# A change to a kernel

A Trainium2 kernel in Tile. Each change is traced through the code before it is run; then its result is given, and at the end why.

## The inputs

From the reference program:

~~~python
D_MODEL = 1024
BATCH = 1
SEQ = 256
DEPTH = 1
DEC_BATCH = 1
DEC_SEQ = 2048
PAST_LEN = 512
GRID_W = 64
N_HEADS = 4
HEAD_DIM = 64
V_DIM = 2 * HEAD_DIM
ATTN_WIDTH = N_HEADS * V_DIM
QK_WIDTH = N_HEADS * 2 * HEAD_DIM
N_FOUR_GROUPS = 4
FOUR_GROUP = 128
FOUR_WIDTH = N_FOUR_GROUPS * FOUR_GROUP
PROJ_WIDTH = 2 * QK_WIDTH + ATTN_WIDTH + FOUR_WIDTH
MIX_WIDTH = ATTN_WIDTH + FOUR_WIDTH
D_FF = 4 * D_MODEL
ROPE_BASE = 10000.0
ROPE_AXIS_DIM = HEAD_DIM // 2
Q_BLOCK = 128
EPS = 1e-6
kernel_name = "hybrid_diffattn_fnet_prefix_dit_step"
_drawn_inputs = setup_inputs
def setup_inputs(seed: int = 0) -> dict:
    key = jax.random.key(seed)
    ks = jax.random.split(key, 24)
    f32 = jnp.float32
    nrm = lambda k, shape, s: (jax.random.normal(k, shape, f32) * s)
    return {
        'x_prompt': nrm(ks[0], (BATCH, SEQ, D_MODEL), 1.0),
        'x_sample': nrm(ks[1], (DEC_BATCH, DEC_SEQ, D_MODEL), 1.0),
        'c': nrm(ks[2], (DEC_BATCH, D_MODEL), 1.0),
        'cache_k': nrm(ks[3], (DEC_BATCH, DEPTH, PAST_LEN, N_HEADS, 2, HEAD_DIM), 1.0),
        'cache_v': nrm(ks[4], (DEC_BATCH, DEPTH, PAST_LEN, N_HEADS, V_DIM), 1.0),
        'c_ctx': nrm(ks[5], (D_MODEL,), 1.0),
        'w_mod': nrm(ks[6], (DEPTH, D_MODEL, 6 * D_MODEL), 0.5 * D_MODEL ** -0.5),
        'b_mod': nrm(ks[7], (DEPTH, 6 * D_MODEL), 0.02),
        'norm1_g': 1.0 + nrm(ks[8], (DEPTH, D_MODEL), 0.02),
        'w_in': nrm(ks[9], (DEPTH, D_MODEL, PROJ_WIDTH), D_MODEL ** -0.5),
        'q_norm_g': 1.0 + nrm(ks[10], (DEPTH, HEAD_DIM), 0.02),
        'k_norm_g': 1.0 + nrm(ks[11], (DEPTH, HEAD_DIM), 0.02),
        'lambda_q1': nrm(ks[12], (DEPTH, HEAD_DIM), 0.1),
        'lambda_k1': nrm(ks[13], (DEPTH, HEAD_DIM), 0.1),
        'lambda_q2': nrm(ks[14], (DEPTH, HEAD_DIM), 0.1),
        'lambda_k2': nrm(ks[15], (DEPTH, HEAD_DIM), 0.1),
        'subln_g': 1.0 + nrm(ks[16], (DEPTH, V_DIM), 0.02),
        'w_four': nrm(ks[17], (DEPTH, N_FOUR_GROUPS, FOUR_GROUP, FOUR_GROUP), FOUR_GROUP ** -0.5),
        'w_out': nrm(ks[18], (DEPTH, MIX_WIDTH, D_MODEL), MIX_WIDTH ** -0.5),
        'norm2_g': 1.0 + nrm(ks[19], (DEPTH, D_MODEL), 0.02),
        'w1': nrm(ks[20], (DEPTH, D_MODEL, D_FF), D_MODEL ** -0.5),
        'w2': nrm(ks[21], (DEPTH, D_FF, D_MODEL), D_FF ** -0.5),
    }
def setup_inputs(seed=0):
    import zlib
    import numpy as np
    out = dict(_drawn_inputs(seed))
    spreads = {}
    factors = {'cache_k': 4.783,
     'cache_v': 4.024,
     'norm1_g': 3.117,
     'q_norm_g': 8.0,
     'k_norm_g': 2.759,
     'lambda_q1': 8.0,
     'lambda_k1': 3.667,
     'lambda_q2': 64.0,
     'lambda_k2': 8.0,
     'subln_g': 23.943,
     'norm2_g': 6.17}
    for name, (base, spread) in spreads.items():
        noise = np.random.default_rng([zlib.crc32(name.encode()), seed]).standard_normal(out[name].shape)
        drawn = base * np.exp(spread * noise) if base else spread * noise
        out[name] = __import__('jax').numpy.asarray(drawn.astype(out[name].dtype))
    for name, factor in factors.items():
        out[name] = (out[name] * factor).astype(out[name].dtype)
    return out
~~~

## The kernel

This version passes the check below. Parts that the changes do not touch are left out, as marked.

~~~python
import functools
import math
from contextlib import ExitStack
import numpy as np
import concourse.bass as bass
import concourse.tile as tile
from concourse import mybir
from concourse.masks import make_identity
F32 = mybir.dt.float32
F32R = mybir.dt.float32r
AF = mybir.ActivationFunctionType
ALU = mybir.AluOpType
# ... lines 13 to 15 left out
P = 128
# ... lines 17 to 20 left out
NT = NP + NS
PAST = 512
H = 4
# ... lines 24 to 27 left out
TSTEP, AVS = 5.2, 6
FULL = (4, 14)
PSCALE = 512 / math.sqrt(256 * 128)
def f32(ap):
    return ap.bitcast(F32)
def body(tc, a, out):
    nc = tc.nc
    ctx = ExitStack()
    with ctx:
# ... lines 37 to 46 left out
        kd = [scratch(f"kd{s}", [H, 2, P, NK[s]]) for s in range(2)]
        vd = [scratch(f"vd{s}", [H, P, NK[s] // P, 2, P]) for s in range(2)]
        qd = [scratch(f"qd{s}", [H, (NS, NP)[s] // 256, P, 2, 2, 256]) for s in range(2)]
        att = [scratch(f"att{i}", [512, 2 * P]) for i in range(NT // 256)]
        rsd = [scratch(f"rs{h}", [NT // 256, 256]) for h in range(H)]
# ... lines 52 to 55 left out
        hop = [[scratch(f"hd{p}_{b}", [P, 4, 384]) for b in range(3)] for p in range(8)]
# ... lines 57 to 110 left out
        def setup_gains(pool, lq):
# ... lines 112 to 119 left out
            nc.vector.tensor_reduce(ls, lq[:, 0:2, :], axis=AX.X, op=ALU.add)
# ... lines 121 to 142 left out
        def mod_group_v(t2, sums, gi, w):
            for s in range(2):
                acc = t2(f"macc{gi}_{s}")
                for k in range(KD):
# ... lines 147 to 149 left out
                    else:
                        nc.vector.scalar_tensor_tensor(acc, wk, sc, acc, op0=ALU.mult, op1=ALU.add)
                nc.vector.tensor_reduce(sums[:, gi % 4, s, :], acc.rearrange("p (c i) -> p c i", i=32), axis=AX.X, op=ALU.add,
                                        apply_transpose=True)
        FIN = {}
# ... lines 155 to 170 left out
        def gate_store(t2, pps, n):
            c0 = (16, 40)[n]
            pr = pps.tile([P, 512], F32, tag="pg", name=f"pgate{n}")
            gr = t2(f"gr{n}")
            nc.tensor.transpose(pr[0:16, 0:P], modc[:, c0:c0 + 8, :].rearrange("p k s -> p (k s)"), ident)
            nc.scalar.copy(gr[0:16, 0:P], pr[0:16, 0:P])
            for s in range(2):
                nc.scalar.dma_start(gates[n][s].rearrange("(k p) -> k p", p=P), gr[s:16:2, 0:P])
# ... lines 179 to 184 left out
        def norm_sq(pool, xt, nm):
# ... lines 186 to 188 left out
            nc.vector.tensor_scalar(ss, ss, 1.0 / D, EPS, op0=ALU.mult, op1=ALU.add)
# ... lines 190 to 194 left out
        def norm(pool, xt, nm, dst=None):
            norm_sq(pool, xt, nm)
            norm_scale(xt, dst)
        def mod_T(pool, pps, xn, scale, shift0, s, nm, bufs=1):
# ... lines 199 to 210 left out
        with ExitStack() as c1:
# ... lines 212 to 240 left out
            def squares(i, m):
# ... lines 242 to 246 left out
                nc.vector.tensor_reduce(ss[:, m * 8:m * 8 + 8], sq.rearrange("p (g d) -> p g d", d=64), axis=AX.X, op=ALU.add)
                c = slice(m * 8, m * 8 + 8)
                nc.vector.tensor_scalar(ss[:, c], ss[:, c], 1.0 / 64, EPS, op0=ALU.mult, op1=ALU.add)
# ... lines 250 to 294 left out
            def head_T(src, nm):
                pt = pp.tile([P, 4, P], F32, tag="pt", name=f"pt{nm}")
                for h in range(H):
# ... lines 298 to 302 left out
                return [f32(x).rearrange("p (h t) -> p h t", h=H) for x in (hi, lo)]
# ... lines 304 to 325 left out
            def v_split(s, kt, src, nm):
# ... lines 327 to 329 left out
                for x, t in enumerate((hi, lo)):
                    nc.sync.dma_start(vd[s][:, :, kt, x, :].rearrange("h p e -> p h e"), f32(t).rearrange("p (h e) -> p h e", h=H))
# ... lines 332 to 384 left out
            with tc.manual_schedule():
                with tc.tile_pool(name="p0r", bufs=3) as rows, tc.tile_pool(name="p0m", bufs=KD - 3, side="right") as more:
# ... lines 387 to 400 left out
                    for k in range(KD):
                        for gi, w in enumerate((512, 512, 256)):
                            nc.tensor.matmul(pr[gi][0:2, :w], cols[:, k:k + 9:8], wm[k][:, gi * 512:gi * 512 + w], start=(k == 0), stop=(k == KD - 1))
                        for s in range(2):
# ... lines 405 to 407 left out
                            else:
                                nc.vector.scalar_tensor_tensor(acc[s], wk, sc, acc[s], op0=ALU.mult, op1=ALU.add)
# ... lines 410 to 419 left out
                with tc.tile_pool(name="p0h", bufs=6, reuse_waits="tile") as halves:
# ... lines 421 to 440 left out
                    for s in range(2):
                        nc.vector.tensor_reduce(sums[:, s, :], acc[s].rearrange("p (c i) -> p c i", i=32), axis=AX.X, op=ALU.add,
# ... lines 443 to 459 left out
                    def h_first(b):
                        for k in range(4 * b, 4 * b + 4):
                            sc, sh, dst = scale1[:, k, 1:2], modc[:, k, 1:2], h0[b][:, k % 4, :]
                            if k in (2, 3):
                                nc.vector.tensor_scalar(dst, at0(k), sc, sh, op0=ALU.mult, op1=ALU.add)
# ... lines 465 to 634 left out
        with ExitStack() as c2:
# ... lines 636 to 724 left out
            REV = {}
            def reverse(n, t):
                d, T = DD[n], n // P // 2
                REV[n, t] = ps = pp.tile([P, 512], F32, tag="y", name=f"rev{n}_{t}", bufs=3)
                nc.tensor.matmul(ps, jm, d[2 * T - 1 - t], start=True, stop=t == 0)
                if t:
                    nc.tensor.matmul(ps, k0, d[2 * T - t], start=False, stop=True)
            def even_odd(n, t):
                if (n, t) not in REV:
                    reverse(n, t)
                d, T, ps = DD[n], n // P // 2, REV.pop((n, t))
# ... lines 736 to 738 left out
                if t == 0:
                    V.tensor_copy(o[0:1, :], d[T][0:1, :])
# ... lines 741 to 756 left out
            def after(*at_):
                for fn, *args in AFTER.get(at_, ()):
                    fn(*args)
            def head_T2(m, pt):
                for h in range(H):
                    nc.tensor.transpose(pt[:, h * P:h * P + P], qko[m][:, h * P:h * P + P], ident)
                return [f32(x).rearrange("p (h t) -> p h t", h=H) for x in split(pt, f"qkT{LAST}_{m}")]
# ... lines 764 to 838 left out
        with ExitStack() as c3_:
            aks = [kv_even.enter_context(tc.tile_pool(name="a_ke", bufs=1, side="right", reuse_waits="tile")),
                   c3_.enter_context(tc.tile_pool(name="a_ko", bufs=1, side="right", reuse_waits="tile"))]
            at = c3_.enter_context(tc.tile_pool(name="a_t", bufs=2, reuse_waits="tile"))
# ... lines 843 to 846 left out
            pS = c3_.enter_context(tc.tile_pool(name="a_ps", bufs=5, space=PSUM, reuse_waits="tile"))
# ... lines 848 to 879 left out
            class Group:
                def __init__(self, hd, g):
                    self.hd, self.g, self.nm = hd, g, f"{hd.nm}_{g}"
# ... lines 883 to 886 left out
                    self.edge = 20 * g - 1 if hd.h == hd.s == 0 and g < 2 else None
                    self.last = hd.h == H - 1 and g == NS // 256 - 1
                    self.drain = hd.h == H - 1 and g == NS // 256 - 2
                def qload(self):
                    self.Q = at.tile([P, 2, 2, 256], F32R, tag="Q", name=f"Q{self.nm}", bufs=3)
                    nc.sync.dma_start(f32(self.Q), qd[self.hd.s][self.hd.h, self.g])
                    if self.nm == "s0_0":
                        shift(at, 128, "a")
                    self.op = aks[0] if self.last else at
# ... lines 896 to 905 left out
                    return (pS if tag == "S" else pT).tile([P, 512], F32, tag=tag, name=nm)
                def fill(self, j, m, b):
                    if m == 0 and b == 0:
                        nm = f"{self.nm}_{j}"
                        self.mx[j] = at.tile([P, 2, 8], F32, tag="mx", name=f"mx{nm}", bufs=4)
                        self.sm[j] = at.tile([P, 2, 8], F32, tag="smx", name=f"sm{nm}", bufs=4)
                        self.tot[j] = at.tile([P, 4], F32, tag="tot", name=f"tot{nm}", bufs=4)
                    w = min(512, self.hd.nk - b * 512)
                    S = self.bank(f"S{self.nm}_{j}_{m}_{b}", "S")
                    for x in range(2):
                        nc.tensor.matmul(S[:, :w], self.Q[:, x, m, j * P:j * P + P], self.hd.KS[m][:, b * 512:b * 512 + w],
                                         start=(x == 0), stop=(x == 1))
                    self.S[j, m, b] = S[:, :w]
                def rowmax(self, j, m, b):
                    nc.vector.tensor_reduce(self.mx[j][:, m, b:b + 1], self.S[j, m, b], axis=AX.X, op=ALU.max)
                def comb(self, j, m):
                    nc.vector.tensor_reduce(self.mx[j][:, m, 6:7], self.mx[j][:, m, 0:self.hd.nbk], axis=AX.X, op=ALU.max, negate=True)
                def exp(self, j, m, b):
                    nk, nm = self.hd.nk, f"{self.nm}_{j}"
                    c0 = b * 512
                    S = self.S.pop((j, m, b))
                    w = S.shape[1]
                    if m == 0:
                        if b == 0:
                            self.p0[j] = ap.tile([P, nk], F32, tag="P0", name=f"P0{nm}")
                        dst = self.p0[j][:, c0:c0 + w]
                    else:
                        x = int(c0 >= PCUT)
                        if (j, x) not in self.p1:
                            self.p1[j, x] = at.tile([P, min(nk, (PCUT, 2560 - PCUT)[x])], F32, tag=f"P1{x}_{self.hd.s}", name=f"P1{nm}_{x}")
                        dst = self.p1[j, x][:, c0 - x * PCUT:c0 - x * PCUT + w]
                    nc.scalar.activation(dst, S, AF.Exp, bias=self.mx[j][:, m, 6:7], accum_out=self.sm[j][:, m, b:b + 1])
                def combine(self, j):
                    nk, tot = self.hd.nk, self.tot[j]
                    nc.vector.tensor_reduce(tot[:, 0:2], self.sm[j][:, :, 0:self.hd.nbk], axis=AX.X, op=ALU.add)
                    nc.vector.reciprocal(tot[:, 2:3], tot[:, 1:2])
                    nc.gpsimd.tensor_scalar(tot[:, 3:4], tot[:, 0:1], tot[:, 2:3], nlam, op0=ALU.mult, op1=ALU.mult)
                    nc.gpsimd.tensor_scalar(self.s0e[:, j:j + 1], tot[:, 0:1], tot[:, 0:1], EPS, op0=ALU.mult, op1=ALU.mult)
                    for x in range(2):
                        lo, hi = (512 if j and self.last else 0, PCUT)[x], min(nk, (PCUT, 2560)[x])
                        if hi <= lo:
                            continue
                        p = self.p1[j, x][:, lo - x * PCUT:hi - x * PCUT]
                        d = self.p0[j][:, lo:hi]
                        nc.gpsimd.tensor_scalar(p, p, tot[:, 3:4], 0.0, op0=ALU.mult, op1=ALU.add)
                        nc.gpsimd.tensor_add(d, d, p)
                def combine_v(self, j):
                    d = self.p0[j][:, 0:512]
                    nc.vector.scalar_tensor_tensor(d, self.p1[j, 0][:, 0:512], self.tot[j][:, 3:4], d, op0=ALU.mult, op1=ALU.add)
                def tr(self, kb):
                    if not kb:
                        self.edge = -1 if self.last else None
                    if self.drain and kb == 10:
                        self.edge = -1
                    pt = self.bank(f"pt{self.nm}_{kb}", "pt")
                    for t in range(2):
                        for j in range(2):
                            c = (t * 2 + j) * P
                            nc.tensor.transpose(pt[:, c:c + P], self.p0[j][:, (kb + t) * P:(kb + t + 1) * P], ident)
                    self.pt[kb] = pt
                def ah(self, kb):
                    full = kb in self.hd.vf
                    t = at.tile([P, 512], F32 if full else F32R, tag="af" if full else "ah", name=f"ah{self.nm}_{kb}", bufs=2 if full else 4)
                    (nc.vector.tensor_copy if self.drain and kb == FULL[0] else nc.scalar.copy)(t, self.pt[kb])
                    self.A[kb] = [t]
                def al(self, kb):
                    t = at.tile([P, 512], F32R, tag="al", name=f"al{self.nm}_{kb}", bufs=4)
                    nc.vector.tensor_sub(t, self.pt[kb], f32(self.A[kb][0]))
                    self.A[kb].append(t)
                def mul(self, kb):
                    if self.po is None:
                        self.po = PRO()
                    A = self.A.pop(kb)
                    for t in range(2):
                        c = slice(t * 256, t * 256 + 256)
                        first = self.nmul == 0
                        self.nmul += 1
                        last = self.nmul == self.hd.nkt
                        if len(A) == 1:
                            x = P if kb in self.half and not t else 0
                            nc.tensor.matmul(self.po[:, x:256], self.hd.vf[kb][:, t, :], A[0][:, t * 256 + x:t * 256 + 256], start=first, stop=last)
                        else:
                            mm3(self.po[:, 0:256], self.hd.V[:, kb + t, 0, :], self.hd.V[:, kb + t, 1, :], A[0][:, c], A[1][:, c], first, last)
                def mul_part(self, kb):
                    self.half.append(kb)
                    nc.tensor.matmul(self.po[:, 0:P], self.hd.vf[kb][:, 0, :], self.A[kb][0][:, 0:P], start=False, stop=False)
                def o1(self):
# ... lines 993 to 999 stand in the diff
                        nc.tensor.matmul(PRO()[:, 256 + 2 * self.hd.s + j:257 + 2 * self.hd.s + j], self.osq[:, j * P:j * P + P], ones, start=True, stop=True)
                def o5(self):
                    self.oss = self.op.tile([P, 4], F32, tag="oss", name=f"oss{self.nm}")
                    nc.vector.scalar_tensor_tensor(self.oss[:, 0:2], PRO()[:, 256 + 2 * self.hd.s:258 + 2 * self.hd.s], 1.0 / P, self.s0e, op0=ALU.mult, op1=ALU.add)
                def opow(self):
                    pow_mhalf(self.oss[:, 2:4], self.oss[:, 0:2], 2)
                def place(self):
# ... lines 1007 to 1020 stand in the diff
                    super().qload()
                    self.tl = [at.tile([P, 10], F32, tag="tlp", name=f"tl{self.nm}_{j}") for j in range(2)]
                def scores(self, j, m):
                    for x in range(2):
                        nc.tensor.matmul(PRO()[:, 256:512], self.Q[:, x, m, j * P:j * P + P], self.hd.KS[m],
                                         start=False, stop=(x == 1), skip_group_check=True)
                def rowmax(self, j, m):
                    nc.vector.tensor_reduce(self.tl[j][:, m:m + 1], PRO()[:, 256:512], axis=AX.X, op=ALU.max, negate=True)
                def exp(self, j, m):
                    d = at.tile([P, 256], F32, tag=f"P{m}_1", name=f"P{m}{self.nm}_{j}", bufs=2 - m)
                    (self.p1 if m else self.p0)[j] = d
                    nc.scalar.activation(d, PRO()[:, 256:512], AF.Exp, bias=self.tl[j][:, m:m + 1], accum_out=self.tl[j][:, 2 + m:3 + m])
                def combine(self, j):
                    t, p = self.tl[j], self.p1[j]
                    nc.vector.reciprocal(t[:, 4:5], t[:, 3:4])
                    nc.gpsimd.tensor_scalar(t[:, 5:6], t[:, 2:3], t[:, 4:5], nlam, op0=ALU.mult, op1=ALU.mult)
                    nc.gpsimd.tensor_scalar(self.s0e[:, j:j + 1], t[:, 2:3], t[:, 2:3], EPS, op0=ALU.mult, op1=ALU.mult)
                    nc.gpsimd.tensor_scalar(p, p, t[:, 5:6], 0.0, op0=ALU.mult, op1=ALU.add)
                    nc.gpsimd.tensor_add(self.p0[j], self.p0[j], p)
                def ah(self):
                    t = at.tile([P, 512], F32R, tag="ahp", name=f"ah{self.nm}", bufs=1)
                    nc.scalar.copy(t, self.pt[0])
                    self.A[0] = [t]
                def al(self):
                    t = at.tile([P, 512], F32R, tag="alp", name=f"al{self.nm}", bufs=1)
                    nc.vector.tensor_sub(t, self.pt[0], f32(self.A[0][0]))
                    self.A[0].append(t)
                def mul(self):
                    (ah, al), V = self.A[0], self.hd.V
                    for t in range(2):
                        c = slice(t * 256, t * 256 + 256)
# ... lines 1052 to 1058 stand in the diff
                ev.append((t, len(ev), fn, args))
            T = TSTEP
            u = T / 5.0
            def load_wout():
                ak = aks[0]
                wv = a["w_out"][0].rearrange("(k p) n -> p k n", p=P)
                ts = [ak.tile([P, NK[0]], F32R, tag=f"KS{m}_0", name=f"wout{m}") for m in range(2)]
                ts.append(ak.tile([P, NK[0] // P, 2, P], F32R, tag="V_0", name="wout2").rearrange("p t x e -> p (t x e)"))
                for n, k in ((0, 0), (0, 1), (1, 2), (1, 3), (2, 4), (2, 5), (2, 6), (2, 7)):
                    w = f32(ts[n])[:, k % 2 * D:k % 2 * D + D] if n < 2 else f32(ts[n])[:, (k - 4) * D:(k - 3) * D]
                    nc.sync.dma_start(w, wv[:, k, :])
                    WOUT.append(w)
                MIX0.append(f32(ts[2])[:, 4 * D:5 * D].rearrange("p (k t) -> p k t", t=P))
                nc.sync.dma_start(MIX0[0][:, 4:8, :], four[:, 0:P].rearrange("(k p) t -> p k t", p=P))
            def mix0_load():
                nc.sync.dma_start(MIX0[0][:, 0:4, :], att[0][:, 0:P].rearrange("(k p) t -> p k t", p=P))
            for h in range(H):
                hd, hp = Head(0, h), Head(1, h)
                base = h * 32 * T
                add(base - 18 * T + 0.7 if h else -3.04 * T, hd.load_k)
                add(base - 14 * T + 0.7 if h else 0.9 * T, hd.load_v)
                add(base + 2 * T + 0.7, hp.load_k)
                add(base + 2 * T + 0.71, hp.load_v)
                gp = Prompt(hp, 0)
                G = [base + (AVS + 4 * g) * T for g in range(8)]
                add(G[1] - 3 * T, gp.qload)
                for j in range(2):
                    for m in range(2):
                        for t, fn in ((0.4, gp.scores), (0.85, gp.rowmax), (2.7, gp.exp)):
# ... lines 1088 to 1095 stand in the diff
                    add(base - (4 if h or g > 1 else 3) * T + 0.6 * u if base else -3.03 * T, gr.qload)
                    for st in range(4):
                        j, m = divmod(st, 2)
                        t0 = base + st * T
                        for b in range(hd.nbk):
                            add(t0 - T + (0.76 + 0.66 * b) * u, gr.fill, j, m, b)
                            add(t0 - T + (1.26 + 0.66 * b) * u, gr.rowmax, j, m, b)
                            add(t0 + 0.66 * b * u, gr.exp, j, m, b)
                        add(t0 - 0.45 * u, gr.comb, j, m)
                        if m:
                            add(t0 + (4.5 if gr.last and j else 5.9) * u, gr.combine, j)
                            if gr.last and j:
                                add(t0 + T + 5.3 * u, gr.combine_v, j)
                    kbs = list(range(0, hd.nkt, 2))
                    for q in range(4):
                        w = base + (AVS + q) * T
                        if q % 2 == 0:
                            order = [kbs.pop(0) for _ in range(2)]
                            tr_t, ah_t, al_t = [0.7, 2.2], [3.3, 3.8], [4.6, 5.2]
                        else:
                            order = [kbs.pop(0) for _ in range(3)]
                            tr_t, ah_t, al_t = [0.7, 2.2, 3.86], [3.3, 3.8, 4.4], [None, 4.6, 5.2]
                        for n, kb in enumerate(order):
                            add(w + tr_t[n] * u, gr.tr, kb)
                            add(w + (2.0 if gr.drain and kb == FULL[0] else ah_t[n]) * u, gr.ah, kb)
                            if al_t[n]:
                                add(w + al_t[n] * u, gr.al, kb)
                            add(w + T + (3.9 + 0.01 * n) * u, gr.mul, kb)
# ... lines 1124 to 1137 stand in the diff
        ORDER = (1, 6, 2, 7, 5, 4, 3)
        NF = DFF // P // 2
        w1s = a["w1"][0].rearrange("(k p) f -> p k f", p=P)
        RAW, HR = {}, {}
        def bf(q):
            b, f = divmod(q, NF)
            return b, (NF - 1 - f if b % 2 else f)
        def raw(nm, src):
            t = ms1.tile([P, 512], F32, tag="raw", name=nm, bufs=8)
            nc.sync.dma_start(t.rearrange("p (k f) -> p k f", f=src.shape[-1]) if len(src.shape) == 3 else t, src)
            return t
        def w_load(q):
            RAW[q] = {}
            for n in range(2):
                c0 = n * (DFF // 2) + bf(q)[1] * P
                for m in range(2):
                    nm = f"a{n + 1}{m + 1}"
                    RAW[q][nm] = raw(f"{nm}_{q}", w1s[:, 4 * m:4 * m + 4, c0:c0 + P])
        def hr_load(nm, src):
            t = ms1.tile([P, 4, 384], F32, tag="hr", name=nm, bufs=3)
            nc.sync.dma_start(t, src)
            return t
        def h_load(b, p):
            HR[b, p] = hr_load(f"hr{b}_{p}", hop[p][b])
        OPB, AHEAD = 9, 6
        PO = (1, 2, 6, 7, 5, 3, 4)
        w2s = a["w2"][0].rearrange("(n k p) o -> p n k o", p=P, k=16)
        TR, TO, SR, SO, own = {}, {}, {}, {}, {}
        def op(nm, shared=True):
            if shared:
                return [ms2.tile([P, 512], F32R, tag=f"op{x}", name=f"op{x}{nm}", bufs=OPB) for x in "hl"]
            return [own["wk"].tile([P, 512], F32R, tag=f"t{x}", name=f"t{x}{nm}", bufs=16 + AHEAD - OPB) for x in "hl"]
        def t_load(n):
            p, k = PO[n // 16], n % 16
            TR[n] = []
            for rc in {1: (11,), 2: (21,), 3: (22,), 5: (0,), 7: (1,), 6: (2,), 4: (2, 21)}[p]:
                r, c = divmod(rc, 10)
                src = w2s[:, r - 1, k, (c - 1) * 512:c * 512] if r else tsum[k][:, c]
                TR[n].append(raw(f"b{rc}_{n}", src))
        def t_prep(n):
            src, *more = TR.pop(n)
            for t in more:
                nc.vector.tensor_sub(src, src, t)
            hi, lo = op(f"T{n}", n % (16 + AHEAD) < OPB)
            nc.scalar.copy(hi, src)
            nc.vector.tensor_sub(lo, src, f32(hi))
            TO[n] = hi, lo
        def s_load(m):
            i, r = divmod(m, 12)
            b, c = divmod(r, 4)
            SR[m] = hr_load(f"sr{m}", sop[PO[i]][b][:, 4 * c:4 * c + 4, :])
        def s_prep(m):
            src = SR[m // 2][:, m % 2 * 2:m % 2 * 2 + 2, :]
            pool, bufs = (ms2s, 2) if m % 3 < 2 else (own["t6"], 1)
            hi, lo = (pool.tile([P, 2, 384], F32R, tag=f"s{x}", name=f"s{x}{m}", bufs=bufs) for x in "hl")
            nc.scalar.copy(hi, src)
            nc.vector.tensor_sub(lo, src, f32(hi))
            SO[m] = hi, lo
        LEAD = 4
        NQ = 3 * NF
        TSETS = [b * NF + q for b, q0, w in ((0, 4, 5), (1, 1, 6), (2, 1, 5)) for q in range(q0, q0 + 2 * w, 2)]
        ITEMS = []
        for q in range(NQ):
            ITEMS += [(q, 1), (q, 6)] + ([(q - 1, 3)] if q else []) + [(q, 2), (q, 7), (q, 5), (q, 4)]
        ITEMS.append((NQ - 1, 3))
        def wset(q):
            return q - 1 if q and q % NF == 0 else q
        WO5, HO, LO, hp = {}, {}, [], {}
        LEFT = {1: "a11", 2: "a12", 3: "s4", 4: "a22", 5: "s1", 6: "s2", 7: "s3"}
        def w_cast(n):
            if n < len(ITEMS):
                q, p = wset(ITEMS[n][0]), ITEMS[n][1]
                if (q, p) not in WO5:
                    WO5[q, p] = op(f"W{q}_{p}")
                    nc.scalar.copy(WO5[q, p][0], RAW[q][LEFT[p]])
                    LO.append((q, p))
        def w_low():
            for q, p in LO:
                hi, lo = WO5[q, p]
                nc.vector.tensor_sub(lo, RAW[q][LEFT[p]], f32(hi))
# ... lines 1218 to 1274 left out
        with c3o, ExitStack() as c4, ExitStack() as c4x, ExitStack() as c4w:
            tm = c4.enter_context(tc.tile_pool(name="o_m", bufs=2, reuse_waits="tile"))
            wl1 = c4.enter_context(tc.tile_pool(name="o_wl", bufs=1, reuse_waits="tile"))
            t4 = c4.enter_context(tc.tile_pool(name="o_t", bufs=2, reuse_waits="tile"))
# ... lines 1279 to 1288 left out
            def w_split(hf, k0=0, k1=KD):
                c = slice(hf * 512, hf * 512 + 512)
                wh, wl = WO[hf]
                for k in range(k0, k1):
                    if k < H:
# ... lines 1294 to 1344 left out
            def finish(i):
# ... lines 1346 to 1356 left out
                T = [t4.tile([P, 4, P], F32, tag="ht", name=f"ht{n}_{t}", bufs=6) for n in range(4)]
                nc.gpsimd.tensor_sub(T[0], b12, b11)
                nc.gpsimd.tensor_sub(T[1], b22, T[0])
                nc.gpsimd.tensor_sub(T[2], b22, b12)
                nc.gpsimd.tensor_sub(T[3], T[1], b21)
                for p, src in ((1, b11), (6, T[1]), (2, b21), (7, T[2]), (5, T[0]), (4, T[3]), (3, b22)):
                    nc.sync.dma_start(hop[p][b][:, :, c], src)
            with tc.manual_schedule():
# ... lines 1365 to 1375 left out
                for fn in LASTO[:2]:
                    fn()
                w_split(1, 4)
                out_mm(s0, 1, 2, 4)
                for fn in LASTO[2:]:
                    fn()
# ... lines 1382 to 1437 left out
        with c5r, ExitStack() as c5:
            hp.update((p, c5.enter_context(tc.tile_pool(name=f"m_h{p}", bufs=1, reuse_waits="tile"))) for p in (3, 4, 5, 7, 2))
# ... lines 1440 to 1517 left out
            FIN = {}
            def flat(nm):
                return ms1.tile([P, 4, 384], F32, tag="hr", name=nm, bufs=3).rearrange("p a b -> p (a b)")
            def fin_norm():
# ... lines 1522 to 1526 left out
                nc.vector.tensor_scalar(fss[:, 2:3], fss[:, 2:3], 1.0 / D, EPS, op0=ALU.mult, op1=ALU.add)
# ... lines 1528 to 1547 left out
            def fin_sums(n):
                b11, b21, b12, b22 = FIN["a"][:, 0], FIN["a"][:, 1], FIN["h"][:, 0:4, :], FIN["h"][:, 4:8, :]
                if n == 0:
                    T = FIN["T"] = flat("tf").rearrange("p (n k t) -> p n k t", n=3, t=P)
                    nc.vector.tensor_sub(T[:, 0], b12, b11)
                    nc.vector.tensor_sub(T[:, 1], b22, T[:, 0])
                else:
                    T = FIN["T"]
                    nc.vector.tensor_sub(b12, b22, b12)
                    nc.vector.tensor_sub(T[:, 2], T[:, 1], b21)
                    FIN["t"] = ((5, T[:, 0]), (6, T[:, 1]), (7, b12), (4, T[:, 2]), (3, b22))
# ... lines 1559 to 1561 left out
            FINISH = {10: (fin_norm, ()), 12: (fin_scale, ()), 13: (fin_T, (0,)), 14: (fin_T, (1,)), 15: (fin_T, (2,)),
# ... lines 1563 to 1565 left out
            with tc.manual_schedule():
                for n, (q, p) in enumerate(ITEMS):
# ... lines 1568 to 1589 left out
                    fn, args = FINISH.get(n, (None, ()))
                    if fn:
                        fn(*args)
# ... lines 1593 to 1808 left out
~~~

## The check

Each version is built for the chip and then run in the instruction-level simulator with its race detector on. The run must end, and the outputs must be finite and agree with the reference within bounds. A version can fail by a data race, a semaphore race, a deadlock, NaN or inf, wrong values, a read of memory that it has not written, or a refusal by the build. The simulator fills memory that was never written with NaN and refuses most reads of bytes that still belong to an earlier tile. Tile gives a tile its slot at its first write; tiles of one tag take their slots in the order in which the code first writes them, while other ready work may be reordered; a deadlock over slots is found when the kernel is built.

## Change 1, to the kernel above

~~~diff
--- before.py
+++ after.py
@@ -993,7 +993,7 @@
                     self.oT = self.op.tile([P, 256], F32, tag="oT", name=f"oT{self.nm}", bufs=1 if self.last else 2)
                     nc.scalar.copy(self.oT, self.po[:, 0:256])
                 def oq(self):
-                    self.osq = self.op.tile([P, 256], F32, tag="rb", name=f"osq{self.nm}", bufs=2)
+                    self.osq = self.op.tile([P, 256], F32, tag="P1_1" if self.hd.s else "osq", name=f"osq{self.nm}", bufs=1)
                     nc.scalar.activation(self.osq, PRO()[:, 256 * self.hd.s:256 * self.hd.s + 256], AF.Square)
                 def o2(self):
                     for j in range(2):
@@ -1007,14 +1007,17 @@
                     return nc.gpsimd if self.last else nc.sync, self.hd.tok0 // 2 + self.g
                 def o6(self):
                     q, n = self.place()
-                    q.dma_start(rsd[self.hd.h][n].rearrange("(j p) -> p j", p=P), self.oss[:, 2:4])
+                    q.dma_start(rsd[self.hd.h][n].rearrange("(p j) -> p j", j=2), self.oss[:, 2:4])
                 def o7(self):
                     q, n = self.place()
-                    self.rb = self.op.tile([P, 256], F32, tag="rb", name=f"rb{self.nm}", bufs=2)
+                    self.rb = self.op.tile([P, 256], F32, tag="P0_1" if self.hd.s else "rb", name=f"rb{self.nm}", bufs=2 if self.hd.s else 1)
                     q.dma_start(self.rb, rsd[self.hd.h][n:n + 1].partition_broadcast(P).rearrange("p o d -> p (o d)"))
                 def o8(self):
                     q, n = self.place()
-                    nc.gpsimd.tensor_mul(self.oT, self.oT, self.rb)
+                    v = self.oT.rearrange("p (j t) -> p j t", j=2)
+                    nc.gpsimd.tensor_mul(v, v, self.rb.rearrange("p (t j) -> p j t", j=2))
+                def o9(self):
+                    q, n = self.place()
                     q.dma_start(att[n][self.hd.hc], self.oT)
             class Prompt(Group):
                 def qload(self):
@@ -1052,7 +1055,7 @@
                         for n, (l, r) in enumerate(((0, ah), (1, ah), (0, al))):
                             nc.tensor.matmul(PRO()[:, 256:512], V[:, t, l, :], r[:, c], start=False, stop=(t == 1 and n == 2), skip_group_check=True)
                 def o1(self):
-                    self.oT = self.op.tile([P, 256], F32, tag="oT", name=f"oT{self.nm}", bufs=2)
+                    self.oT = f32(at.tile([P, 512], F32R, tag="ahp", name=f"oT{self.nm}", bufs=1))[:, 0:256]
                     nc.scalar.copy(self.oT, PRO()[:, 256:512])
             ev = []
             def add(t, fn, *args):
@@ -1088,8 +1091,8 @@
                             add(G[1 + 2 * j + m] + t * u, fn, j, m)
                     add(G[2 + 2 * j] + 8 * u, gp.combine, j)
                 for t, fn, *args in ((0.25, gp.tr, 0), (0.9, gp.ah), (1.4, gp.al), (17.0, gp.mul), (20.85, gp.oq), (21.3, gp.o1),
-                                     (28.61, gp.o2), (30.3, gp.o5), (35.25, gp.opow), (37.0, gp.o6), (41.0, gp.o7),
-                                     (45.25 if h == H - 1 else 55.25, gp.o8)):
+                                     (28.61, gp.o2), (30.3, gp.o5), (35.25, gp.opow), (38.0, gp.o6), (43.5, gp.o7),
+                                     (51.3, gp.o8), (54.0, gp.o9)):
                     add(G[5] + t * u, fn, *args)
                 for g in range(hd.ng):
                     gr = Group(hd, g)
@@ -1124,14 +1127,14 @@
                             if q == 3 and not n:
                                 add(w + 3.95 * u, gr.mul_part, kb)
                     w = base + (AVS + 5) * T + 1.0 * u
-                    for t, fn in ((0, gr.oq), (0.4, gr.o1), (2.6, gr.o2), (4.25, gr.o5), (9.2, gr.opow), (11.0, gr.o6), (14.0, gr.o7), (19.2, gr.o8)):
+                    for t, fn in ((0, gr.oq), (0.4, gr.o1), (2.6, gr.o2), (4.25, gr.o5), (9.2, gr.opow), (12.0, gr.o6), (17.5, gr.o7), (25.2, gr.o8), (28.0, gr.o9)):
                         if gr.last and t > 1:
                             LASTO.append(fn)
                         else:
                             add(w + t * u, fn)
                     base += 4 * T
             add(base - 16 * T, load_wout)
-            add(base + (AVS - 2) * T + 0.7 * u, mix0_load)
+            add(base + (AVS - 1) * T + 0.7 * u, mix0_load)
             with tc.manual_schedule():
                 for _, _, fn, args in sorted(ev, key=lambda e: (e[0], e[1])):
                     fn(*args)
~~~

### Trace

1. Hunks in order.
 - `oq`: the `osq` tile moves from tag `rb` (bufs 2) to `P1_1` (prompt) or `osq` (sample), bufs 1, [P,256] F32.
 - `o6`: the DRAM layout of `rsd[h][n]` becomes `(p j)`.
 - `o7`: the `rb` tile goes to `P0_1` bufs 2 (prompt) or `rb` bufs 1 (sample).
 - `o8`/`o9`: the multiply uses 3-D views, and the store to `att` becomes `o9`.
 - `Prompt.o1`: `oT` comes from tag `ahp`, viewed as F32, first 256 columns.
 - Event times: prompt `o6`..`o9` at 38.0, 43.5, 51.3, 54.0; sample at 12.0, 17.5, 25.2, 28.0.
 - `mix0_load` moves from (AVS-2)T to (AVS-1)T.

2. Does the new layout still give each token its own scale? `o6` writes `rsd[2p+j] = oss[p, 2+j]`, where `o2` puts tokens `j*P:j*P+P` in column j, so p is the token within block j. `o7` broadcasts, giving `rb[:, 2t+j]`. `o8` views oT as `p (j t) -> p j t`, column 128j+t, and rb as `p (t j) -> p j t`, column 2t+j. For j=1, t=5: oT column 133, rb column 11, written by `oss[5, 3]`, which is token 133. For j=0, t=127: column 127 against 254. All 256 columns pair correctly. Both views are [P,2,128], so shapes agree.

3. Operands of `o8`: GpSimd, all in SBUF. Output and first input are the same view, element for element, so in-place use is harmless. The rb view steps within a partition only (j step 1, t step 2). No PSUM operand. `o6` now moves 8 contiguous bytes per partition, 128×8 = 1024 bytes, filling the row of 256 floats; `o7` reads exactly those.

4. Sample slots in `at`. One group is 4T = 20u, and w is G[g]+26u. `osq` lives 0 to 2.6u, and the next is written at 20u: one buffer suffices. `rb` lives 17.5u to 25.2u; the next group's `o7` is at 37.5u, after this `o8`: one buffer suffices. `oT` lives 0.4u to 28.0u; the group after the next first writes at 40.4u, so at most two are live against bufs 2. Head boundaries keep the spacing, because `base` continues by 4T.

5. Could `o9` be emitted before `o8`, or `o7` before `o6`? Events are sorted by time: 12.0 < 17.5 < 25.2 < 28.0 and 38.0 < 43.5 < 51.3 < 54.0. The order is kept for both classes.

6. Prompt tag `P1_1`. `Prompt.exp` with m=1 uses `f"P{m}_1"`, bufs `2 - m` = 1, [P,256] F32: same shape and count as `osq`. For j=1, its last reader is `combine` at G[4]+8u. `oq` comes at G[5]+20.85u, long after. `o2` reads `osq` at G[5]+28.61u. The next head's m=1 exp comes at its G[2]+2.7u, which is G[5]+102.7u. There is no circular wait. The sample `Group.exp` tags are `P10_0` and `P11_0` (`f"P1{x}_{self.hd.s}"`), so they do not collide.

7. Prompt tag `P0_1`, bufs 2 = `2 - m` for m=0. The two p0 tiles are last read by `gp.tr` at G[5]+0.25u. `rb` takes a slot at 43.5u and is read at 51.3u. The next head's exp is at G[5]+82.7u for j=0 and at +122.7u for j=1. At every point a slot is free from earlier code.

8. Prompt tag `ahp`. The cast hi tile is read by `al` at 1.4u and by `gp.mul` at 17.0u. `o1` allocates at 21.3u, after both; shape and dtype [P,512] F32R match. `oT` is last read by `o9` at 54.0u, and the next head's `ah` comes at 160.9u. `f32(...)[:, 0:256]` has the same form as `f32(ts[n])[:, ...]`. ScalarE writes 256 columns and only those are read, so no NaN from columns 256-511. `self.oT` is then an AP, and `rearrange` on an AP works, as at `f32(x).rearrange`.

9. `oss` is in `at`, default bufs 2. Relative to the prompt's G[5], sample tiles live 10.25-18, 30.25-38.0 and 50.25-58; the prompt's lives 30.3-38.0. At most two are live. Before this change the prompt's ended at 37.0, so the extension does not reach the next allocation.

10. Last sample group: `self.op = aks[0]`. Tags `osq` and `rb`, one buffer each, take 2×1024 bytes, as the old two-buffer `rb` did. In `at` the sum is also 1024+1024, and the prompt tiles go into tags already that size. Space does not grow.

11. `LASTO` now holds `o2, o5, opow, o6, o7, o8, o9`: seven entries. The consumer runs `LASTO[:2]`, then `LASTO[2:]`, so `o9` is issued. Its queue is `nc.gpsimd` for both DMA directions, as `place()` returns. The readers of the last `att` block are in left-out lines after it.

12. Does `mix0_load` still follow the last store into `att[0]`? After the loop base is 128T, so it sits at 133T+0.7u = 133.14T. The last prompt has G[5] = 96T+26T = 122T, and `o9` at 54u gives 132.8T. So it is emitted earlier. With the old 132.14T the load would have preceded that store and could have read unwritten `att[0]` rows; the moved time closes this. If `att[0]` were a sample group instead, its store is far earlier still. Both are DMAs on sync, and the Trainium skill's DMA page says that sharing a queue does not order a dependent read; the wait must come from Tile's dependency tracking on `att`. The definition of `scratch` is left out; the store and load keep the same queues and the same emission relation.

13. Tail of the block: group 6 has w = 131.2T. Its `o7` is at 134.7T, `o8` at 136.24T, `o9` at 136.8T. Group 7's `oq`/`o1` at 135.2T fall between, but use `aks[0]`. Every event is emitted inside the block before the `at` pool closes, and the `oT` slot stays held until `o9` completes. No new wait points forward in emission order.

14. PSUM: `oq`, `o1` and `o2` keep their banks, columns and times; only SBUF destinations changed. The prompt's `o2` at 28.61u still follows `o1` at 21.3u, so columns 258-259 are overwritten after the copy.

15. Weighing: layouts match, slot lifetimes fit and the later stores stay before their printed readers. The riskiest new access is the `mix0_load` read of `att[0]` against the prompt's delayed `o9`; `add(base + (AVS - 1) * T + 0.7 * u, mix0_load)` closes it, 133.14T against 132.8T. The forecast is a pass, with the left-out `scratch` and c4 lines as the residual doubt.

Verdict before the run: it passes the check (chance of passing: 88 in 100).

### Result

The version passed the check.

## Why change 1 passed

A near version deadlocked:

~~~text
DeadlockException: Deadlock detected!
Tile oTs0_5_7343 (needed by I-7344, InstTensorCopy from kernel.py::994) is waiting for a slot of tag 'oT' of pool 'a_t' (bufs=2); all of that tag's slots are held by oTp0_0_7273, oTs0_4_7045.
Tile Ss1_0_0_0_3_7360 (needed by I-7361, InstMatmult from kernel.py::916) is waiting for a slot of tag 'S' of pool 'a_ps' (bufs=5); all of that tag's slots are held by Ss0_7_1_1_3_7291, Ss0_7_1_1_4_7297, Ss1_0_0_0_0_7335, Ss1_0_0_0_1_7345, Ss1_0_0_0_2_7350.
If the tiles on a line above must be live at the same time, raise bufs= for their tag or give some of them another tag.
  line 1807, in kernel: with tile.TileContext(nc, schedule_with_timeline_sim=True) as tc:
~~~

From that version to this one:

~~~diff
--- before.py
+++ after.py
@@ -1056,5 +1056,5 @@
                             nc.tensor.matmul(PRO()[:, 256:512], V[:, t, l, :], r[:, c], start=False, stop=(t == 1 and n == 2), skip_group_check=True)
                 def o1(self):
-                    self.oT = self.op.tile([P, 256], F32, tag="oT", name=f"oT{self.nm}", bufs=2)
+                    self.oT = f32(at.tile([P, 512], F32R, tag="ahp", name=f"oT{self.nm}", bufs=1))[:, 0:256]
                     nc.scalar.copy(self.oT, PRO()[:, 256:512])
             ev = []
~~~

The tightest place is tag `oT` of pool `a_t`, with two slots. This change stretches a sample group's `oT`. `o1` writes it 26.4u after its own `G`, and `o9` now reads it last at 54.0u. That is 27.6u, against a group spacing of 20u, so two sample tiles overlap regularly.

Relative to the prompt's `G[5]`, s0_4 holds a slot from 6.4u to 34.0u and s0_5 asks for one at 26.4u. A prompt `oT` in the same tag would hold one from 21.3u to 54.0u, making three tiles for two slots. The near version's message shows this: `oTs0_5` waits while `oTp0_0` and `oTs0_4` hold both slots. The store that frees s0_4 is emitted at 34.0u, after the blocked copy. The waiting `S` tile is likely a consequence.

The line that prevents it is `tag="ahp"` in `Prompt.o1`. That slot's hi tile is last read by `mul` at 17.0u, and the next head's `ah` comes at 160.9u, well after `o9`.

The earlier passing kernel could share `oT` because `o8` also did the store, freeing s0_4 at 25.2u, before 26.4u. The deciding rule, that a first write waits for a free slot of its tag, comes from the message and the check's stated terms.

On a chip. No chip run of this version is shown, and a pass in the simulator leaves that open.

The trace in hindsight. The forecast was right. Steps 4 and 8 decide it together: step 4 counts two live sample `oT` tiles against two slots, and step 8 shows the prompt's tile fits `ahp`. The trace never adds the prompt's 21.3u to 54.0u to step 4's count, so it does not say that the move is necessary rather than merely safe. Step 12 rested on the left-out definition of `scratch` and step 11 on left-out readers. The pass settles, for the simulator, that the `att[0]` load and the last group's store are ordered well enough.

To carry over. When a change delays the last read of a tile that is allocated once per loop trip, compare the new lifetime with the trip spacing, then add every other user of the same tag in emission order before trusting `bufs`.
